# A change to a kernel

A Trainium2 kernel in Tile for eight cores. Each change is traced through the code before it is run; then its result is given, and at the end why.

## The inputs

From the reference program:

~~~python
D_MODEL = 1024
BATCH = 1
SEQ = 256
DEPTH = 1
HEAD_DIM = 64
BRANCH_HEADS = 6
BRANCH_WIDTH = BRANCH_HEADS * HEAD_DIM
N_BRANCH = 5
MOBA_BLOCK = 256
MOBA_TOPK = 3
MOBA_QCHUNK = 64
DILATED_GROUPS = ((128, 1), (512, 4), (2048, 16))
N_DIL_GROUPS = 3
BAND = 128
FOX_BLOCK = 128
GDN_CHUNK = 64
CONV_K = 4
MEM_LEN = 256
MEM_HEADS = 4
MEM_HEAD_DIM = BRANCH_WIDTH // MEM_HEADS
A_QKV = 3 * BRANCH_WIDTH
B_QK = 2 * N_DIL_GROUPS * BRANCH_WIDTH
B_V = BRANCH_WIDTH
C_QKV = 3 * BRANCH_WIDTH
C_F = BRANCH_HEADS
D_QKV = 3 * BRANCH_WIDTH
D_BETA = BRANCH_HEADS
D_DECAY = BRANCH_HEADS
E_Q = BRANCH_WIDTH
Z_W = N_BRANCH * BRANCH_WIDTH
MERGE_W = N_BRANCH * D_MODEL
IN_SPLIT_SIZES = (A_QKV, B_QK, B_V, C_QKV, C_F, D_QKV, D_BETA, D_DECAY, E_Q, Z_W, MERGE_W)
D_IN = A_QKV + B_QK + B_V + C_QKV + C_F + D_QKV + D_BETA + D_DECAY + E_Q + Z_W + MERGE_W
DEEPNORM_ALPHA = (2 * DEPTH) ** 0.25
DEEPNORM_BETA = (8 * DEPTH) ** -0.25
NEG = -1e30
LN_EPS = 1e-5
RMS_EPS = 1e-6
def setup_float32(seed: int = 0) -> dict:
    key = jax.random.key(0)
    ks = jax.random.split(key, 16)
    nrm = jax.random.normal
    x = nrm(ks[0], (BATCH, SEQ, D_MODEL), jnp.float32)
    mem = nrm(ks[1], (BATCH, MEM_LEN, D_MODEL), jnp.float32)
    mem_ln_g = 1.0 + 0.02 * nrm(ks[2], (D_MODEL,), jnp.float32)
    mem_ln_b = 0.02 * nrm(ks[3], (D_MODEL,), jnp.float32)
    w_in = nrm(ks[4], (DEPTH, D_MODEL, D_IN), jnp.float32) * D_MODEL ** -0.5
    b_in = 0.02 * nrm(ks[5], (DEPTH, D_IN), jnp.float32)
    conv_w = nrm(ks[6], (DEPTH, CONV_K, D_QKV), jnp.float32) * CONV_K ** -0.5
    a_log = jnp.log(jax.random.uniform(ks[7], (DEPTH, BRANCH_HEADS), jnp.float32, 1.0, 16.0))
    dt = jnp.exp(jax.random.uniform(ks[8], (DEPTH, BRANCH_HEADS), jnp.float32, np.log(1e-3), np.log(1e-1)))
    dt_bias = dt + jnp.log(-jnp.expm1(-dt))
    gdn_norm_w = 1.0 + 0.02 * nrm(ks[9], (DEPTH, HEAD_DIM), jnp.float32)
    w_mem_kv = nrm(ks[10], (DEPTH, D_MODEL, 2 * BRANCH_WIDTH), jnp.float32) * D_MODEL ** -0.5
    w_branch = nrm(ks[11], (DEPTH, N_BRANCH, BRANCH_WIDTH, D_MODEL), jnp.float32) * (BRANCH_WIDTH ** -0.5 * DEEPNORM_BETA)
    w_out = nrm(ks[12], (DEPTH, D_MODEL, D_MODEL), jnp.float32) * (D_MODEL ** -0.5 * DEEPNORM_BETA)
    ln_g = 1.0 + 0.02 * nrm(ks[13], (DEPTH, D_MODEL), jnp.float32)
    ln_b = 0.02 * nrm(ks[14], (DEPTH, D_MODEL), jnp.float32)
    return {'x': x, 'mem': mem, 'mem_ln_g': mem_ln_g, 'mem_ln_b': mem_ln_b, 'w_in': w_in, 'b_in': b_in, 'conv_w': conv_w, 'a_log': a_log, 'dt_bias': dt_bias, 'gdn_norm_w': gdn_norm_w, 'w_mem_kv': w_mem_kv, 'w_branch': w_branch, 'w_out': w_out, 'ln_g': ln_g, 'ln_b': ln_b}
def setup_float32(seed=0):
    import zlib
    import numpy as np
    out = dict(_drawn_inputs(seed))
    spreads = {}
    factors = {'mem': 5.7,
     'mem_ln_g': 8.0,
     'mem_ln_b': 24.464,
     'b_in': 8.0,
     'a_log': 2.93,
     'gdn_norm_w': 64.0,
     'w_mem_kv': 5.579,
     'ln_g': 7.523,
     'ln_b': 7.871}
    for name, (base, spread) in spreads.items():
        noise = np.random.default_rng([zlib.crc32(name.encode()), seed]).standard_normal(out[name].shape)
        drawn = base * np.exp(spread * noise) if base else spread * noise
        out[name] = jnp.asarray(drawn.astype(out[name].dtype))
    for name, factor in factors.items():
        out[name] = (out[name] * factor).astype(out[name].dtype)
    return out
def setup_inputs():
    return {k: jnp.asarray(v).astype(jnp.bfloat16) for k, v in setup_float32(0).items()}
~~~

## The kernel

This version passes the check below. Parts that the changes do not touch are left out, as marked.

~~~python
import contextlib
import numpy as np
import ml_dtypes
import concourse.bass as bass
from concourse import mybir
BF = mybir.dt.bfloat16
F16 = mybir.dt.float16
F32 = mybir.dt.float32
AF = mybir.ActivationFunctionType
ALU = mybir.AluOpType
AX = mybir.AxisListType
ET = mybir.EngineType
NEGM = -1e30
ALPHA = 2.0 ** 0.25
GROUPS = [list(range(8))]
ALL = ("core_a", "core_b", "hbm")
OFF_D = 4998
OFF_SM2 = 6150
OFF_EQ = 6162
OFF_Z = 6546
OFF_M = 8466
def input_shard_spec():
    return {"mem": (None, ALL, None), "w_branch": (None, None, None, ALL), "w_out": (None, ALL, None)}
# ... lines 24 to 40 left out
def kernel(tc, ins, outs, dbg=None):
    nc = tc.nc
    out = outs[0]
    V, A, P, T, SP = nc.vector, nc.scalar, nc.gpsimd, nc.tensor, nc.sync
# ... lines 45 to 51 left out
    with contextlib.ExitStack() as es:
# ... lines 53 to 57 left out
        def sb(shape, dt, name):
            return pool.tile(shape, dt, name=name)
        def psP(shape, dt=F32):
            return pP.tile(shape, dt, name="psP", tag="P")
        def psS(shape, dt=F32):
            return pS.tile(shape, dt, name="psS", tag="S")
        def psD(shape, dt=F32):
            return pD.tile(shape, dt, name="psD", tag="D")
        queued = []
        gate = []
        def last_of(engine):
            return next(i.name for i in reversed(list(nc.cur_bb.bb.instructions)) if i.engine == engine)
        def load(out, in_, window=5):
            ins_ = SP.dma_start(out=out, in_=in_).ins
            if gate:
                tc.add_manual_dep(ins_, gate.pop(), mybir.DependencyInfo(mybir.DependencyClass.Sync, mybir.DependencyReason.DATA), reason="load gate")
            if len(queued) >= window:
                tc.add_manual_dep(ins_, queued[-window], mybir.DependencyInfo(mybir.DependencyClass.Sync, mybir.DependencyReason.DATA), reason="load window")
            queued.append(ins_.name)
# ... lines 77 to 80 left out
        A.dma_start(out=x_t[1][:], in_=xv[:, 1])
        memr = sb([128, 256], BF, "memr")
        A.dma_start(out=memr[:], in_=ins["mem"][0].rearrange("s (q f) -> (s q) f", q=4))
        grp = sb([128, 128], F32, "grp")
        brow = sb([1, 36], BF, "brow")
        P.dma_start(out=brow[:, 0:24].rearrange("a (u c) -> a u c", u=2), in_=b_row[:, 4992:4992 + 2 * 1158].rearrange("a (u c) -> a u c", u=2)[:, :, 0:12])
        P.dma_start(out=brow[:, 24:30], in_=ins["a_log"][:, :])
        P.dma_start(out=brow[:, 30:36], in_=ins["dt_bias"][:, :])
        P.dma_start(out=grp[:], in_=tg_d[:, :])
# ... lines 90 to 96 left out
        P.affine_select(out=ident[:], in_=ident[:], pattern=[[-1, 128]], compare_op=ALU.is_equal, fill=0.0, base=0, channel_multiplier=1)
# ... lines 98 to 106 left out
        U = sb([128, 4, 128], F32, "U")
# ... lines 108 to 111 left out
        P.dma_start(out=cwr[0:4].rearrange("j (f c) -> j f c", f=3),
                    in_=ins["conv_w"][0].rearrange("j (f c) -> j f c", f=3)[:, :, ds(hd * 64, 64)])
        P.dma_start(out=cwr[4:5].rearrange("j (f c) -> j f c", f=3),
                    in_=b_row[:, OFF_D:OFF_D + 1152].rearrange("j (f c) -> j f c", f=3)[:, :, ds(hd * 64, 64)])
        P.dma_start(out=rowm[0:8], in_=ins["mem_ln_g"][:].rearrange("(k p) -> k p", p=128))
        P.dma_start(out=rowm[8:16], in_=ins["mem_ln_b"][:].rearrange("(k p) -> k p", p=128))
        P.affine_select(out=U[:, 0:2], in_=U[:, 0:2], pattern=[[0, 2], [1, 128]], compare_op=ALU.is_ge, fill=0.0, base=0, channel_multiplier=-1)
# ... lines 119 to 129 left out
        load(out=wf[1][:], in_=w_in[:, :, ds(o_up, 384)])
        bzr = sb([2, 128], BF, "bzr")
        def pool_rows():
            P.dma_start(out=rows[0:5], in_=b_row[0, OFF_M:OFF_M + 5120].rearrange("(n c) -> n c", n=5)[:, ds(pid * 128, 128)])
            P.dma_start(out=rows[5:7, 0:96], in_=b_row[0, OFF_EQ:OFF_EQ + 3840].rearrange("(n c) -> n c", n=2)[:, ds(he * 96, 96)])
            P.dma_start(out=bzr[0:1, 0:64], in_=b_row[:, OFF_D:OFF_D + 384][:, ds(hd * 64, 64)])
            P.dma_start(out=bzr[0:1, 64:128], in_=b_row[:, OFF_Z + 1152:OFF_Z + 1536][:, ds(hd * 64, 64)])
            P.dma_start(out=bzr[1:2, 0:64], in_=ins["gdn_norm_w"][:, :])
            P.dma_start(out=bzr[1:2, 64:128], in_=ins["gdn_norm_w"][:, :])
        wqz = sb([128, 8, 128], BF, "wqz")
        load(out=wqz[:, :, 0:64], in_=w_in[:, :, OFF_D:OFF_D + 384][:, :, ds(hd * 64, 64)])
        load(out=wqz[:, :, 64:128], in_=w_in[:, :, OFF_Z + 1152:OFF_Z + 1536][:, :, ds(hd * 64, 64)])
        tb_s = sb([128, 768], BF, "tb_s")
        load(out=tb_s[:], in_=tb_d[:, :])
        catd, catp = tb_s[:, 0:384], tb_s[:, 384:768]
        wkvm = ins["w_mem_kv"][0].rearrange("(k p) c -> p k c", p=128)
        wE = [sb([128, 8, 96], BF, f"wE{i}") for i in range(4)]
        load(out=wE[2][:], in_=wkvm[:, :, 0:384][:, :, ds(he * 96, 96)])
        wM = [sb([128, 8, 128], BF, f"wM{n}") for n in range(5)]
        def load_m(n):
            load(out=wM[n][:], in_=w_in[:, :, OFF_M + 1024 * n:OFF_M + 1024 * n + 1024][:, :, ds(pid * 128, 128)])
        wbrE = sb([96, 4, 128], BF, "wbrE")
        wbr = sb([96, 4, 4, 128], BF, "wbr")
        wout = sb([128, 1024], BF, "wout")
        xr = sb([128, 256], BF, "xr")
        lng = sb([128, 2, 256], BF, "lng")
        ones = sb([128, 256], BF, "ones")
        V.memset(ones[:], 1.0)
        hk = sb([128, 259], BF, "hk")
        V.memset(hk[:, 0:3], 0.0)
        hq = sb([64, 259], BF, "hq")
        V.memset(hq[:, 0:3], 0.0)
        Fs = sb([128, 8, 256], BF, "Fs")
        V.memset(Fs[:, 6:8], 0.0)
        mhalf = sb([128, 2], F32, "mhalf")
        V.memset(mhalf[:], -0.5)
        phalf = sb([128, 2], F32, "phalf")
        V.memset(phalf[:], 0.5)
        Fr = sb([128, 8, 256], BF, "Fr")
        memg = sb([128, 8, 8, 32], F16, "memg")
        mems = sb([128, 8, 32], F16, "mems")
        oS = sb([128, 3, 256], BF, "oS")
        ogA = sb([128, 4, 2, 256], BF, "ogA")
        ogB = sb([128, 4, 256], BF, "ogB")
        oEs = sb([96, 128], BF, "oEs")
        oER = sb([96, 8, 128], BF, "oER")
        oDs = sb([64, 256], BF, "oDs")
        ogD = sb([128, 4, 256], BF, "ogD")
        Oe = [sb([128, 1024], BF, f"Oe{t}") for t in range(2)]
        Zr = sb([128, 8, 256], BF, "Zr")
        fin = sb([128, 256], BF, "fin")
        finR = sb([128, 8, 256], BF, "finR")
        cc = es.enter_context(tc.collective(
            replica_groups=GROUPS,
            shared_outs=[Fr[:], memg[:], ogA[:], ogB[:], oER[:], ogD[:], Zr[0:64], Zr[64:128], finR[:]],
            sems=9))
        sF, sMm, sO, sO2, sE, sD, sZ0, sZ1, sFin = cc.sems
        mst = sb([128, 2], F32, "mst")
        mag = sb([128, 4], F32, "mag")
        mn = sb([128, 256], F16, "mn")
        colm = sb([128, 16], F32, "colm")
        def dummies(n):
            pwarm = psD([128, 256])
            for _ in range(n):
                T.matmul(pwarm[:], lhsT=warm[:, 0:128], rhs=warm[:], start=True, stop=True)
        mjunk = sb([128, 256], BF, "mjunk")
        V.tensor_reduce(out=mst[:, 0:1], in_=memr[:], axis=AX.X, op=ALU.add)
        V.scalar_tensor_tensor(out=mjunk[:], in0=memr[:], scalar=1.0, in1=memr[:], op0=ALU.mult, op1=ALU.mult, accum_out=mst[:, 1:2])
        dummies(14)
        xT = sb([128, 8, 256], BF, "xT")
        for t in range(2):
            px = [psP([128, 4, 128], BF), psS([128, 4, 128], BF)]
            for k in range(8):
                T.transpose(px[k // 4][:, k % 4, :], x_t[t][:, 128 * k:128 * k + 128], ident[:])
            V.tensor_copy(out=xT[:, 0:4, 128 * t:128 * t + 128], in_=px[0][:])
            A.copy(out=xT[:, 4:8, 128 * t:128 * t + 128], in_=px[1][:])
        dummies(6)
        pool_rows()
        Um = sb([128, 2, 128], F32, "Um")
        P.tensor_copy(out=Um[:, 0], in_=U[:, 0])
        P.tensor_scalar(out=Um[:, 1], in0=U[:, 0], scalar1=-1.0, scalar2=None, op0=ALU.add)
        identh = sb([128, 128], F16, "identh")
        V.tensor_copy(out=identh[:], in_=ident[:])
        def mem_stats():
            pms = psD([128, 2])
            T.matmul(pms[:], lhsT=grp[:], rhs=mst[:], start=True, stop=True)
            V.tensor_copy(out=mag[:, 0:2], in_=pms[:])
            V.tensor_tensor(out=mag[:, 2:3], in0=mag[:, 0:1], in1=mag[:, 0:1], op=ALU.mult)
            V.scalar_tensor_tensor(out=mag[:, 3:4], in0=mag[:, 1:2], scalar=1e-5, in1=mag[:, 2:3], op0=ALU.add, op1=ALU.subtract)
            P.tensor_tensor(out=mag[:, 3:4], in0=mag[:, 3:4], in1=mhalf[:, 0:1], op=ALU.pow)
        def mem_norm():
            V.tensor_scalar(out=mn[:], in0=memr[:], scalar1=mag[:, 0:1], scalar2=mag[:, 3:4], op0=ALU.subtract, op1=ALU.mult)
            pcm = psD([128, 16])
            T.matmul(pcm[:], lhsT=rowm[:], rhs=ident[0:16, 0:16], start=True, stop=True)
            V.tensor_copy(out=colm[:], in_=pcm[:])
            pmt = psD([128, 2, 128], F16)
            for t in range(2):
                T.transpose(pmt[:, t, :], mn[:, 128 * t:128 * t + 128], identh[:])
            mt = sb([128, 8, 32], F32, "mt")
            def kqs(ap):
                return ap.rearrange("p (q t) -> p t q", t=2).unsqueeze(3).to_broadcast([128, 2, 4, 32])
            V.tensor_tensor(out=mt[:].rearrange("p (q t) s -> p t q s", t=2), in0=pmt[:].rearrange("p t (s q) -> p t q s", q=4), in1=kqs(colm[:, 0:8]), op=ALU.mult)
            P.tensor_tensor(out=mems[:], in0=mt[:], in1=colm[:, 8:16].unsqueeze(2).to_broadcast([128, 8, 32]), op=ALU.add)
            cc.remote_dma_broadcast_einops(memg[:], mems[:], remote_sem=sMm, repeat="R p k s -> S p R k s")
            cc.wait_inc(sMm, 16, acquire=[memg[:]])
        cwT = sb([128, 2, 5], F32, "cwT")
        col = sb([128, 7], F32, "col")
        colf = sb([128, 6], F32, "colf")
        colz = sb([128, 2], F32, "colz")
        G = sb([128, 2, 2], F32, "G")
        Et = sb([128, 384], F32, "Et")
        def pair():
            return psD([128, 2, 128]), psD([128, 2, 128])
        def split_copy(dst, src):
            A.copy(out=dst[:, 0:2], in_=src[0][:])
            V.tensor_copy(out=dst[:, 2:4], in_=src[1][:])
        def gdn():
# ... lines 247 to 258 left out
            V.scalar_tensor_tensor(out=W2[:], in0=S4[:, :, 0:4:2], scalar=-1.0, in1=S4[:, :, 0:4:2], op0=ALU.mult, op1=ALU.max)
            A.activation(out=W2[:], in_=W2[:], func=AF.Exp, scale=-1.0)
            A.activation(out=W2[:], in_=W2[:], func=AF.Ln, bias=1.0)
            R2 = sb([128, 2, 2], F32, "R2")
            V.tensor_scalar(out=R2[:, :, 0], in0=S4[:, :, 0], scalar1=-1.0, scalar2=0.0, op0=ALU.mult, op1=ALU.max)
            V.tensor_scalar(out=R2[:, :, 1], in0=S4[:, :, 2], scalar1=0.0, scalar2=None, op0=ALU.max)
            ea = sb([128, 2, 2], F32, "ea")
            A.activation(out=ea[:, :, 0], in_=S4[:, :, 3], func=AF.Exp)
            A.activation(out=ea[:, :, 1], in_=S4[:, :, 1], func=AF.Exp, scale=-1.0)
            A.preload_act_table_set("exp_and_others")
            pcw = psD([128, 2, 5])
# ... lines 270 to 296 left out
            thD = sb([128, 256], F32, "thD")
            A.activation(out=thD[:], in_=pcv[:], func=AF.Tanh, scale=0.5)
            ngc = sb([128, 3], F32, "ngc")
            V.tensor_scalar(out=ngc[:, 0:2], in0=pg[:, 0:2], scalar1=-1.0, scalar2=None, op0=ALU.mult)
            V.tensor_tensor(out=ngc[:, 2:3], in0=pg[:, 2:3], in1=ngc[:, 0:1], op=ALU.add)
            A.activation(out=Et[:, 0:128], in_=pE[:, 0:128], func=AF.Exp, bias=ngc[:, 0:1])
            A.activation(out=Et[:, 128:256], in_=pE[:, 128:256], func=AF.Exp, bias=ngc[:, 2:3])
            A.activation(out=Et[:, 256:384], in_=pE[:, 256:384], func=AF.Exp, bias=ngc[:, 1:2])
            beta = sb([128, 2], F32, "beta")
            V.tensor_scalar(out=beta[:], in0=ea[:, :, 1], scalar1=1.0, scalar2=None, op0=ALU.add)
# ... lines 307 to 332 left out
            NT = sb([128, 384], BF, "NT")
# ... lines 334 to 336 left out
            def bc2(m):
                return m.unsqueeze(1).to_broadcast([128, 2, 128])
            NN = sb([128, 4, 128], BF, "NN")
# ... lines 340 to 343 left out
            for t in range(2):
                T.transpose(pn[:, t, :], NN[:, 2 + t, :], ident[:])
            A.copy(out=NN[:, 0:2, :], in_=pn[:])
            P1 = sb([128, 4, 128], BF, "P1")
            for l in range(3):
                P.tensor_tensor(out=Bt[:, l], in0=NTd, in1=bc2(lvm[l]), op=ALU.mult)
            yield
            def square(N_, name):
                p = pair()
                for h in range(2):
                    for t in range(2):
                        T.matmul(p[h][:, t, :], lhsT=N_[:, 2 - 2 * h + t, :], rhs=N_[:, 2 * h + t, :], start=True, stop=True)
                d = sb([128, 4, 128], BF, name)
                yield
                split_copy(d, p)
                return d
            def prod(Pm, N_, name):
                p = pair()
                T.matmul(p[0][:], lhsT=ident[:], rhs=Pm[:, 0:2], start=True, stop=False)
                for t in range(2):
                    T.matmul(p[0][:, t, :], lhsT=Pm[:, 2 + t, :], rhs=N_[:, t, :], start=False, stop=(t == 1))
                for t in range(2):
                    T.matmul(p[1][:, t, :], lhsT=N_[:, t, :], rhs=Pm[:, 2 + t, :], start=True, stop=True)
                d = sb([128, 4, 128], BF, name)
                yield
                A.copy(out=d[:, 0:2], in_=p[0][:])
                V.tensor_tensor(out=d[:, 2:4], in0=p[1][:], in1=Pm[:, 2:4], op=ALU.add)
                return d
# ... lines 372 to 386 left out
            except StopIteration as e_:
                P4 = e_.value
            N8 = sb([128, 2, 128], BF, "N8")
            A.copy(out=N8[:], in_=p8[:])
            yield
            X = yield from prod(P4, N8, "X16")
            yield
            for l in range(3):
                py = [psD([128, 128]), psD([128, 128])]
                Y = sb([128, 2, 128], BF, f"Y{l}")
                for t in range(2):
                    T.matmul(py[t][:], lhsT=Bt[:, l, t, :], rhs=X[:, t, :], start=True, stop=True)
                yield
                A.copy(out=Y[:, 0], in_=py[0][:])
                V.tensor_copy(out=Y[:, 1], in_=py[1][:])
                yield
                Xn = sb([128, 4, 128], BF, f"X{l}")
                if l < 2:
# ... lines 405 to 410 left out
                    yield
                    A.copy(out=Xn[:, 0:2], in_=pz[0][:])
                    V.tensor_tensor(out=Xn[:, 2:4], in0=pz[1][:], in1=X[:, 2:4], op=ALU.add)
                else:
# ... lines 415 to 418 left out
                    yield
                    A.copy(out=Xn[:, 2], in_=pz[0][:])
                    V.tensor_tensor(out=Xn[:, 3], in0=pz[1][:], in1=X[:, 3], op=ALU.add)
                X = Xn
# ... lines 423 to 447 left out
            for t in range(2):
                A.activation(out=junk[:, t], in_=po[:, t], func=AF.Square, accum_out=so[:, t:t + 1])
            V.tensor_copy(out=Osb[:], in_=po[:])
            V.scalar_tensor_tensor(out=so[:], in0=so[:], scalar=1.0 / 64, in1=eq[:], op0=ALU.mult, op1=ALU.add)
# ... lines 452 to 458 left out
            V.tensor_tensor(out=oDs[:], in0=poT[:], in1=st_["zb"][:], op=ALU.mult)
            cc.remote_dma_broadcast_einops(ogD[:], oDs[:], remote_sem=sD, repeat="R (p j) s -> S (R p) j s", sizes=dict(p=16))
            cc.wait_inc(sD, 16, acquire=[ogD[:]])
            yield
        acc = sb([128, 256], BF, "acc")
        tg = sb([128, 5, 256], F32, "tg")
        st_ = {}
        def fill():
            def proj(ps, w, rhs, yld=True):
                for k in range(8):
                    T.matmul(ps, lhsT=w[:, k, :], rhs=rhs(k), start=(k == 0), stop=(k == 7))
                    if k == 3 and yld:
                        yield
                yield
# ... lines 473 to 482 left out
            zd = sb([128, 256], F32, "zd")
            A.activation(out=zd[64:128], in_=pq[64:128], func=AF.Identity, bias=colz[64:128, 0:1])
            yield
            kT, vT, cj, sv = st_["kT"], st_["vT"], st_["cj"], st_["sv"]
# ... lines 487 to 491 left out
            for t in range(2):
                A.activation(out=bv[:, t, :], in_=pv[:, t, :], func=AF.Copy, scale=sv[:, t:t + 1])
            st_["bv"] = bv
            pcq = psP([64, 256])
# ... lines 496 to 498 left out
            tq = sb([64, 256], F32, "tq")
            A.activation(out=tq[:], in_=pcq[:], func=AF.Tanh, scale=0.5)
            zt = sb([128, 256], F32, "zt")
            A.activation(out=zt[64:128], in_=zd[64:128], func=AF.Tanh, scale=0.5)
            P.tensor_scalar(out=zt[64:128], in0=zt[64:128], scalar1=1.0, scalar2=None, op0=ALU.add)
            P.tensor_tensor(out=zt[64:128], in0=zt[64:128], in1=zd[64:128], op=ALU.mult)
# ... lines 505 to 507 left out
            pkE = psP([96, 256])
            yield from proj(pkE[:].rearrange("p (r s) -> p r s", r=8), wE[2], lambda k: memg[:, :, k, :])
            sqq = sb([64, 256], BF, "sqq")
            V.tensor_tensor(out=sqq[:], in0=qT[:], in1=qT[:], op=ALU.mult)
            yield
            kE = sb([96, 256], F16, "kE")
            A.copy(out=kE[:], in_=pkE[:])
            pqE = psP([96, 128])
            yield from proj(pqE[:], wE[0], lambda k: xT[:, k, ds(qt * 128, 128)], False)
# ... lines 517 to 524 left out
            AT = sb([128, 384], BF, "AT")
# ... lines 526 to 539 left out
            PE_ = sb([128, 256], BF, "PE_")
            A.activation(out=PE_[:], in_=pSE[:], func=AF.Exp, bias=smE[:, 0:1], accum_out=smE[:, 1:2])
            pvT = psP([96, 256])
            yield from proj(pvT[:].rearrange("p (r s) -> p r s", r=8), wE[3], lambda k: memg[:, :, k, :])
            vTE = sb([96, 256], BF, "vTE")
            A.copy(out=vTE[:], in_=pvT[:])
            V.reciprocal(out=smE[:, 1:2], in_=smE[:, 1:2])
            dgE = sb([128, 128], BF, "dgE")
# ... lines 548 to 558 left out
            tE = sb([96, 128], F32, "tE")
            A.activation(out=tE[:], in_=zE[:], func=AF.Tanh, scale=0.5)
            ptE = psP([128, 2, 128])
            for m in range(2):
                T.matmul(ptE[:, m, :], lhsT=PE_[:, 128 * m:128 * m + 128], rhs=dgE[:], start=True, stop=True)
            yield
            PTE = sb([128, 2, 128], BF, "PTE")
            A.copy(out=PTE[:], in_=ptE[:])
            V.scalar_tensor_tensor(out=zE[:], in0=tE[:], scalar=1.0, in1=zE[:], op0=ALU.add, op1=ALU.mult)
            yield
# ... lines 569 to 572 left out
            V.tensor_tensor(out=oEs[:], in0=poE[:], in1=zE[:], op=ALU.mult)
            cc.remote_dma_broadcast_einops(oER[:], oEs[:], remote_sem=sE, repeat="R p f -> S p R f")
            cc.wait_inc(sE, 16, acquire=[oER[:]])
        def merges():
            for n in (4, 0, 2, 1, 3):
                yield from merge(n)
        def attend():
            Vn = sb([128, 3, 2, 64], BF, "Vn")
            tz = sb([128, 3, 256], F32, "tz")
            gz = sb([128, 3, 256], BF, "gz")
            bq = [Fr[0:64, 1 + g, :] for g in range(3)]
            bk = [Fr[0:64, 4 + g, :] for g in range(3)]
            nmB = sb([128, 3], F32, "nmB")
            smB = sb([128, 3], F32, "smB")
            PB = sb([128, 3, 3, 128], BF, "PB")
            def scores(ps, q, k, forget):
                T.matmul(ps[:, 0:128], lhsT=q[:, 0:128], rhs=k[:, 0:128], start=True, stop=False)
                T.matmul(ps[:, 128:384], lhsT=q[:, 128:256], rhs=k[:, 0:256], start=False, stop=False)
                if forget:
                    T.matmul(ps[:, 0:256], lhsT=G[:, 0, 0:1].to_broadcast([128, 128]), rhs=Um[:].rearrange("p a c -> p (a c)"), start=False, stop=False)
                    T.matmul(ps[:, 256:384], lhsT=G[:, 1, 0:1].to_broadcast([128, 128]), rhs=U[:, 0], start=False, stop=False)
                T.matmul(ps[:, 0:128], lhsT=ident[:], rhs=catd[:, 0:128], start=False, stop=False)
                T.matmul(ps[:, 256:384], lhsT=ident[:], rhs=catd[:, 0:128], start=False, stop=True)
            def norm_diag(n, sums, engine=None):
                rs = sb([128, 2], F32, f"rs{n}")
                V.reciprocal(out=rs[:], in_=sums)
                dg = sb([128, 2, 128], BF, f"dg{n}")
                for t in range(2):
                    if engine is None:
                        V.tensor_scalar(out=dg[:, t], in0=ident[:], scalar1=rs[:, t:t + 1], scalar2=0.5, op0=ALU.mult, op1=ALU.mult)
                    else:
                        engine.tensor_scalar(out=dg[:, t], in0=ident[:], scalar1=rs[:, t:t + 1], scalar2=0.5, op0=ALU.mult, op1=ALU.mult)
                return dg
            def transp(blocks, dg):
                pt = psS([128, 384])
                for b, (t, parts) in enumerate(blocks):
                    for i, ap in enumerate(parts):
                        T.matmul(pt[:, 128 * b:128 * b + 128], lhsT=ap, rhs=dg[:, t], start=(i == 0), stop=(i == len(parts) - 1))
                return pt
            def tcopy(n, pt, copy):
                PT = sb([128, 384], BF, f"PT{n}")
                copy(out=PT[:], in_=pt[:])
                return PT
            def value(n, PT):
                po_ = psS([128, 256])
                T.matmul(po_[64:128, :], lhsT=Vn[:, n, 0, :], rhs=PT[:, 0:256], start=True, stop=False)
                T.matmul(po_[64:128, 128:256], lhsT=Vn[:, n, 1, :], rhs=PT[:, 256:384], start=False, stop=True)
                return po_
            def gated(n, po_):
                V.tensor_tensor(out=oS[64:128, (0, 2, 1)[n], :], in0=po_[64:128, :], in1=gz[64:128, n, :], op=ALU.mult)
            def tri(Pm):
                return [(0, [Pm[:, 0:128]]), (1, [Pm[:, 128:256]]), (1, [Pm[:, 256:384]])]
            def bscore(b, ps):
                qi, ki = ((0, 0), (1, 0), (1, 1))[b]
                for g in range(3):
                    T.matmul(ps[:, g, :], lhsT=bq[g][:, 128 * qi:128 * qi + 128], rhs=bk[g][:, 128 * ki:128 * ki + 128], start=(g == 0), stop=False)
                T.matmul(ps[:], lhsT=ident[:], rhs=(catp if b == 1 else catd).rearrange("p (g c) -> p g c", g=3), start=False, stop=True)
            def bmax(b, ps):
                V.tensor_reduce(out=nmB[:, b:b + 1], in_=ps[:], axis=AX.XY, op=ALU.max, negate=True)
            def bexp(b, ps):
                c = min(b, 1)
                A.activation(out=PB[:, b], in_=ps[:], func=AF.Exp, scale=0.125, bias=nmB[:, c:c + 1], accum_out=smB[:, b:b + 1])
            def maxes(n, ps):
                nm = sb([128, 2], F32, f"nm{n}")
                V.tensor_reduce(out=nm[:, 0:1], in_=ps[:, 0:128], axis=AX.X, op=ALU.max, negate=True)
                V.tensor_reduce(out=nm[:, 1:2], in_=ps[:, 128:384], axis=AX.X, op=ALU.max, negate=True)
                V.tensor_scalar(out=nm[:], in0=nm[:], scalar1=0.125, scalar2=None, op0=ALU.mult)
                return nm
            def exps(n, ps, nm):
                Pm = sb([128, 384], BF, f"Pm{n}")
                sm = sb([128, 2], F32, f"sm{n}")
                A.activation(out=Pm[:, 0:128], in_=ps[:, 0:128], func=AF.Exp, scale=0.125, bias=nm[:, 0:1], accum_out=sm[:, 0:1])
                A.activation(out=Pm[:, 128:384], in_=ps[:, 128:384], func=AF.Exp, scale=0.125, bias=nm[:, 1:2], accum_out=sm[:, 1:2])
                return Pm, sm
            def gate_z(n):
                P.tensor_scalar(out=tz[64:128, n], in0=tz[64:128, n], scalar1=1.0, scalar2=None, op0=ALU.add)
                P.tensor_tensor(out=gz[64:128, n], in0=tz[64:128, n], in1=Fr[64:128, 5 + n, :], op=ALU.mult)
            psA = psS([128, 384])
            scores(psA, Fr[64:128, 0, :], Fr[64:128, 1, :], False)
            yield
            nmA = maxes(0, psA)
            A.activation(out=tz[64:128], in_=Fr[64:128, 5:8, :], func=AF.Tanh, scale=0.5)
            for n in (0, 2, 1):
                gate_z(n)
            psC = psS([128, 384])
            scores(psC, Fr[64:128, 2, :], Fr[64:128, 3, :], True)
            yield
            PmA, smA = exps(0, psA, nmA)
            nmC = maxes(2, psC)
            psB = [psS([128, 3, 128])]
            bscore(0, psB[0])
            yield
            PmC, smC = exps(2, psC, nmC)
            bmax(0, psB[0])
            V.tensor_scalar(out=nmB[:, 0:1], in0=nmB[:, 0:1], scalar1=0.125, scalar2=None, op0=ALU.mult)
            dgA = norm_diag(0, smA[:])
            psB.append(psS([128, 3, 128]))
            bscore(1, psB[1])
            yield
            bexp(0, psB[0])
            bmax(1, psB[1])
            dgC = norm_diag(2, smC[:], P)
            psB.append(psS([128, 3, 128]))
            bscore(2, psB[2])
            yield
            bmax(2, psB[2])
            V.tensor_tensor(out=nmB[:, 1:2], in0=nmB[:, 1:2], in1=nmB[:, 2:3], op=ALU.min)
            V.tensor_scalar(out=nmB[:, 1:2], in0=nmB[:, 1:2], scalar1=0.125, scalar2=None, op0=ALU.mult)
            yield
            bexp(1, psB[1])
            bexp(2, psB[2])
            pvt = psS([128, 2, 2, 64], BF)
            for n, slot in ((0, 0), (1, 7)):
                for t in range(2):
                    T.transpose(pvt[:, n, t, :], Fr[0:64, slot, 128 * t:128 * t + 128], ident[0:64, 0:64])
            yield
            V.tensor_copy(out=Vn[:, 0:2], in_=pvt[:])
            pvt2 = psS([128, 2, 64], BF)
            for t in range(2):
                T.transpose(pvt2[:, t, :], Fr[64:128, 4, 128 * t:128 * t + 128], ident[64:128, 64:128])
            yield
            V.tensor_copy(out=Vn[:, 2], in_=pvt2[:])
            V.tensor_tensor(out=smB[:, 1:2], in0=smB[:, 1:2], in1=smB[:, 2:3], op=ALU.add)
            ptA = transp(tri(PmA), dgA)
            yield
            PTA = tcopy(0, ptA, A.copy)
            ptC = transp(tri(PmC), dgC)
            yield
            PTC = tcopy(2, ptC, V.tensor_copy)
            voA = value(0, PTA)
            yield
            gated(0, voA)
            voC = value(2, PTC)
            yield
            gated(2, voC)
            cc.remote_dma_broadcast_einops(ogA[:], oS[64:128, 0:2], remote_sem=sO, repeat="R (p j) n s -> S (R p) j n s", sizes=dict(p=16))
            cc.wait_inc(sO, 16, acquire=[ogA[:]])
            dgB = norm_diag(1, smB[:, 0:2])
            yield
            ptB = transp([(0, [PB[:, 0, g] for g in range(3)]), (1, [PB[:, 1, g] for g in range(3)]), (1, [PB[:, 2, g] for g in range(3)])], dgB)
            yield
            PTB = tcopy(1, ptB, A.copy)
            yield
            voB = value(1, PTB)
            yield
            gated(1, voB)
            cc.remote_dma_broadcast_einops(ogB[:], oS[64:128, 2], remote_sem=sO2, repeat="R (p j) s -> S (R p) j s", sizes=dict(p=16))
            cc.wait_inc(sO2, 16, acquire=[ogB[:]])
        bMf = sb([128, 5], F32, "bMf")
        def merge(n):
            if n == 4:
                V.tensor_scalar(out=bMf[:], in0=col[:, 0:5], scalar1=0.5, scalar2=None, op0=ALU.mult)
            pg = psD([128, 256])
            for k in range(8):
                T.matmul(pg[:], lhsT=wM[n][:, k, :], rhs=xT[:, k, :], start=(k == 0), stop=(k == 7))
                if k == 3:
                    yield
            yield
            A.activation(out=tg[:, n], in_=pg[:], func=AF.Tanh, scale=0.5, bias=bMf[:, n:n + 1])
        def fields(u, g):
            pf = (psP if (3 * u + g) % 2 == 0 else psS)([128, 256])
            for k in range(8):
                T.matmul(pf[:], lhsT=wf[u][:, k, 128 * g:128 * g + 128], rhs=xT[:, k, :], start=(k == 0), stop=(k == 7))
                if k == 3:
                    yield
            yield
            for h in range(2):
                dst, src, b = Fs[64 * u:64 * u + 64, 2 * g + h], pf[64 * h:64 * h + 64], colf[64 * h:64 * h + 64, 3 * u + g:3 * u + g + 1]
                if g % 2 == 0:
                    A.activation(out=dst, in_=src, func=AF.Identity, bias=b)
                else:
                    V.tensor_scalar(out=dst, in0=src, scalar1=b, scalar2=None, op0=ALU.add)
            yield
        def first():
            f00 = fields(0, 0)
            next(f00)
            pcf = psD([128, 6])
            T.matmul(pcf[:], lhsT=rowf[:], rhs=ident[0:6, 0:6], start=True, stop=True)
            V.tensor_copy(out=colf[:], in_=pcf[:])
            yield
            yield from f00
            yield from fields(0, 1)
            mem_stats()
            yield from fields(0, 2)
            yield from fields(1, 0)
            mem_norm()
            yield from fields(1, 1)
            yield from fields(1, 2)
            gate.append(last_of(ET.Activation))
            cc.remote_dma_broadcast_einops(Fr[:], Fs[:], remote_sem=sF, rearrange="R p S f -> S p R f")
            cc.wait_inc(sF, 16, acquire=[Fr[:]])
            load(out=wE[0][:], in_=w_in[:, :, OFF_EQ:OFF_EQ + 384][:, :, ds(he * 96, 96)])
            load(out=wE[3][:], in_=wkvm[:, :, 384:768][:, :, ds(he * 96, 96)])
            load(out=wE[1][:], in_=w_in[:, :, OFF_Z + 1536:OFF_Z + 1920][:, :, ds(he * 96, 96)])
            load_m(4)
            load(out=wbrE[:], in_=ins["w_branch"][0, 4].rearrange("(h d) c -> d h c", d=96))
            load_m(0)
            load_m(2)
            load(out=wbr[:].rearrange("p n j c -> p n (j c)"), in_=ins["w_branch"][0, 0:4].rearrange("n (p j) c -> p n (j c)", j=4))
            load_m(1)
            load(out=wout[:], in_=ins["w_out"][0])
            load_m(3)
            for t in range(2):
                load(out=xr[64 * t:64 * t + 64], in_=ins["x"][0, 128 * t:128 * t + 128].rearrange("s (q f) -> (s q) f", q=4)[ds(pid * 64, 64), :])
            for i, nm_ in enumerate(("ln_g", "ln_b")):
                load(out=lng[:, i], in_=ins[nm_][0].rearrange("(q f) -> q f", q=4).unsqueeze(0).to_broadcast([32, 4, 256]))
            yield from fill()
        streams = dict(G=gdn(), F=first(), A=attend(), M=merges())
        order = "GGGFFGFFGFFGFFGFFGFFGFFGFF" + "GFGF" * 4 + "GAGF" * 3 + "GAGFM" + "GAFM" * 30
        for n in order:
            if n == "d":
                if streams:
                    dummies(2)
            elif n in streams and next(streams[n], "end") == "end":
                del streams[n]
        assert not streams
        gn = sb([128, 5, 256], F32, "gn")
        ogs = {0: lambda j: ogA[0:96, j, 0, :], 2: lambda j: ogA[0:96, j, 1, :], 1: lambda j: ogB[0:96, j, :], 3: lambda j: ogD[0:96, j, :]}
        gB = sb([128, 256], BF, "gB")
        def branch(n):
            py = psD([128, 256])
            dst = gB[:] if n == 1 else gn[:, n]
            if n == 4:
                for h in range(4):
                    T.matmul(py[:], lhsT=wbrE[:, h, :], rhs=oER[:, 2 * h:2 * h + 2, :].rearrange("p a b -> p (a b)"), start=(h == 0), stop=(h == 3))
            else:
                for j in range(4):
                    T.matmul(py[:], lhsT=wbr[:, n, j, :], rhs=ogs[n](j), start=(j == 0), stop=(j == 3))
            V.scalar_tensor_tensor(out=dst, in0=tg[:, n], scalar=1.0, in1=py[:], op0=ALU.add, op1=ALU.mult)
        acc2 = sb([128, 256], F32, "acc2")
        branch(3)
        branch(0)
        V.tensor_tensor(out=acc2[:], in0=gn[:, 3], in1=gn[:, 0], op=ALU.add)
        branch(2)
        V.tensor_tensor(out=acc2[:], in0=acc2[:], in1=gn[:, 2], op=ALU.add)
        branch(4)
        branch(1)
        V.tensor_tensor(out=acc[:], in0=acc2[:], in1=gn[:, 4], op=ALU.add)
        pw = [[psP([128, 512]), psP([128, 512])], [psS([128, 512]), psS([128, 512])]]
        def out_proj(y, first):
            for t in range(2):
                for h in range(2):
                    T.matmul(pw[t][h][:], lhsT=y[:, 128 * t:128 * t + 128], rhs=wout[:, 512 * h:512 * h + 512], start=first, stop=not first)
        out_proj(acc, True)
        out_proj(gB, False)
        for t, sZ in enumerate((sZ0, sZ1)):
            A.copy(out=Oe[t][:, 0:512], in_=pw[t][0][:])
            V.tensor_copy(out=Oe[t][:, 512:1024], in_=pw[t][1][:])
            cc.remote_dma_broadcast_einops(Zr[64 * t:64 * t + 64], Oe[t][:], remote_sem=sZ, rearrange="R (S p) (q f) -> S (p q) R f", sizes=dict(q=4))
            cc.wait_inc(sZ, 16, acquire=[Zr[64 * t:64 * t + 64]])
        dummies(12)
        xa = sb([128, 256], F32, "xa")
        V.tensor_scalar(out=xa[:], in0=xr[:], scalar1=ALPHA, scalar2=None, op0=ALU.mult)
        pz = psD([128, 256])
        for r in range(8):
            T.matmul(pz[:], lhsT=ident[:], rhs=Zr[:, r, :], start=(r == 0), stop=(r == 7))
        zf = sb([128, 256], F32, "zf")
        st = sb([128, 2], F32, "st")
        V.scalar_tensor_tensor(out=zf[:], in0=pz[:], scalar=0.5, in1=xa[:], op0=ALU.mult, op1=ALU.add, accum_out=st[:, 0:1])
        zsq = sb([128, 256], F32, "zsq")
        V.scalar_tensor_tensor(out=zsq[:], in0=zf[:], scalar=1.0, in1=zf[:], op0=ALU.mult, op1=ALU.mult, accum_out=st[:, 1:2])
        pst = psD([128, 2])
        T.matmul(pst[:], lhsT=grp[:], rhs=st[:], start=True, stop=True)
        mv = sb([128, 4], F32, "mv")
        V.tensor_copy(out=mv[:, 0:2], in_=pst[:])
        V.tensor_tensor(out=mv[:, 2:3], in0=mv[:, 0:1], in1=mv[:, 0:1], op=ALU.mult)
        V.scalar_tensor_tensor(out=mv[:, 3:4], in0=mv[:, 1:2], scalar=1e-5, in1=mv[:, 2:3], op0=ALU.add, op1=ALU.subtract)
        P.tensor_tensor(out=mv[:, 3:4], in0=mv[:, 3:4], in1=mhalf[:, 0:1], op=ALU.pow)
        V.scalar_tensor_tensor(out=zf[:], in0=zf[:], scalar=mv[:, 0:1], in1=lng[:, 0], op0=ALU.subtract, op1=ALU.mult)
        V.scalar_tensor_tensor(out=fin[:], in0=zf[:], scalar=mv[:, 3:4], in1=lng[:, 1], op0=ALU.mult, op1=ALU.add)
        cc.remote_dma_broadcast_einops(finR[:], fin[:], remote_sem=sFin, repeat="R p f -> S p R f")
        cc.wait_inc(sFin, 16, acquire=[finR[:]])
        for t in range(2):
            (SP if t == 0 else A).dma_start(
                out=out[0, 128 * t:128 * t + 128, :].rearrange("(r p) (q f) -> r (p q) f", r=8, q=4).rearrange("r m f -> m r f"),
                in_=finR[64 * t:64 * t + 64])
        if dbg is not None:
            dbg(nc, locals())
~~~

## The check

Each version is built for the chip and then run in the instruction-level simulator with its race detector on. The run must end, and the outputs must be finite and agree with the reference within bounds. A version can fail by a data race, a semaphore race, a deadlock, NaN or inf, wrong values, a read of memory that it has not written, or a refusal by the build. The simulator fills memory that was never written with NaN and refuses most reads of bytes that still belong to an earlier tile. Tile gives a tile its slot at its first write; tiles of one tag take their slots in the order in which the code first writes them, while other ready work may be reordered; a deadlock over slots is found when the kernel is built. The race detector takes semaphore waits and drains, with what follows from them, as order. Queue order serves between TensorE's matmuls and transposes, except in the row-tile case below; on another engine it does not order a compute instruction's write after an earlier compute instruction's read, whatever the distance. It also counts as data races, when nothing orders them, two engines on one PSUM bank and 32-partition quadrant, reads included; two matmuls from different row tiles of one tiling mode into one bank and quadrant; and two Pool instructions in which different Q7 cores both read or both write the same 16 partitions, the cores being counted from each operand's start partition. A wait on an engine's compute instruction covers its earlier compute instructions. Most reads of SBUF or PSUM bytes last written under another tensor's name are refused, padding included.

## Change 1, to the kernel above

~~~diff
--- before.py
+++ after.py
@@ -181,9 +181,9 @@
         finR = sb([128, 8, 256], BF, "finR")
         cc = es.enter_context(tc.collective(
             replica_groups=GROUPS,
-            shared_outs=[Fr[:], memg[:], ogA[:], ogB[:], oER[:], ogD[:], Zr[0:64], Zr[64:128], finR[:]],
-            sems=9))
-        sF, sMm, sO, sO2, sE, sD, sZ0, sZ1, sFin = cc.sems
+            shared_outs=[Fr[0:64], Fr[64:128], memg[:], ogA[:], ogB[:], oER[:], ogD[:], Zr[0:64], Zr[64:128], finR[:]],
+            sems=10))
+        sF0, sF1, sMm, sO, sO2, sE, sD, sZ0, sZ1, sFin = cc.sems
         mst = sb([128, 2], F32, "mst")
         mag = sb([128, 4], F32, "mag")
         mn = sb([128, 256], F16, "mn")
@@ -647,55 +647,64 @@
             def gate_z(n):
                 P.tensor_scalar(out=tz[64:128, n], in0=tz[64:128, n], scalar1=1.0, scalar2=None, op0=ALU.add)
                 P.tensor_tensor(out=gz[64:128, n], in0=tz[64:128, n], in1=Fr[64:128, 5 + n, :], op=ALU.mult)
-            psA = psS([128, 384])
-            scores(psA, Fr[64:128, 0, :], Fr[64:128, 1, :], False)
-            yield
-            nmA = maxes(0, psA)
-            A.activation(out=tz[64:128], in_=Fr[64:128, 5:8, :], func=AF.Tanh, scale=0.5)
-            for n in (0, 2, 1):
-                gate_z(n)
-            psC = psS([128, 384])
-            scores(psC, Fr[64:128, 2, :], Fr[64:128, 3, :], True)
-            yield
-            PmA, smA = exps(0, psA, nmA)
-            nmC = maxes(2, psC)
             psB = [psS([128, 3, 128])]
             bscore(0, psB[0])
             yield
-            PmC, smC = exps(2, psC, nmC)
             bmax(0, psB[0])
             V.tensor_scalar(out=nmB[:, 0:1], in0=nmB[:, 0:1], scalar1=0.125, scalar2=None, op0=ALU.mult)
-            dgA = norm_diag(0, smA[:])
             psB.append(psS([128, 3, 128]))
             bscore(1, psB[1])
             yield
             bexp(0, psB[0])
             bmax(1, psB[1])
-            dgC = norm_diag(2, smC[:], P)
             psB.append(psS([128, 3, 128]))
             bscore(2, psB[2])
             yield
             bmax(2, psB[2])
             V.tensor_tensor(out=nmB[:, 1:2], in0=nmB[:, 1:2], in1=nmB[:, 2:3], op=ALU.min)
             V.tensor_scalar(out=nmB[:, 1:2], in0=nmB[:, 1:2], scalar1=0.125, scalar2=None, op0=ALU.mult)
-            yield
-            bexp(1, psB[1])
-            bexp(2, psB[2])
             pvt = psS([128, 2, 2, 64], BF)
             for n, slot in ((0, 0), (1, 7)):
                 for t in range(2):
                     T.transpose(pvt[:, n, t, :], Fr[0:64, slot, 128 * t:128 * t + 128], ident[0:64, 0:64])
             yield
+            bexp(1, psB[1])
+            bexp(2, psB[2])
             V.tensor_copy(out=Vn[:, 0:2], in_=pvt[:])
+            yield
+            psA = psS([128, 384])
+            scores(psA, Fr[64:128, 0, :], Fr[64:128, 1, :], False)
+            V.tensor_tensor(out=smB[:, 1:2], in0=smB[:, 1:2], in1=smB[:, 2:3], op=ALU.add)
+            dgB = norm_diag(1, smB[:, 0:2])
+            yield
+            nmA = maxes(0, psA)
+            A.activation(out=tz[64:128], in_=Fr[64:128, 5:8, :], func=AF.Tanh, scale=0.5)
+            for n in (1, 0, 2):
+                gate_z(n)
+            ptB = transp([(0, [PB[:, 0, g] for g in range(3)]), (1, [PB[:, 1, g] for g in range(3)]), (1, [PB[:, 2, g] for g in range(3)])], dgB)
+            yield
+            PTB = tcopy(1, ptB, V.tensor_copy)
+            PmA, smA = exps(0, psA, nmA)
+            psC = psS([128, 384])
+            scores(psC, Fr[64:128, 2, :], Fr[64:128, 3, :], True)
+            yield
+            nmC = maxes(2, psC)
+            voB = value(1, PTB)
+            yield
+            PmC, smC = exps(2, psC, nmC)
+            dgA = norm_diag(0, smA[:])
             pvt2 = psS([128, 2, 64], BF)
             for t in range(2):
                 T.transpose(pvt2[:, t, :], Fr[64:128, 4, 128 * t:128 * t + 128], ident[64:128, 64:128])
             yield
             V.tensor_copy(out=Vn[:, 2], in_=pvt2[:])
-            V.tensor_tensor(out=smB[:, 1:2], in0=smB[:, 1:2], in1=smB[:, 2:3], op=ALU.add)
             ptA = transp(tri(PmA), dgA)
+            dgC = norm_diag(2, smC[:])
             yield
             PTA = tcopy(0, ptA, A.copy)
+            gated(1, voB)
+            cc.remote_dma_broadcast_einops(ogB[:], oS[64:128, 2], remote_sem=sO2, repeat="R (p j) s -> S (R p) j s", sizes=dict(p=16))
+            cc.wait_inc(sO2, 16, acquire=[ogB[:]])
             ptC = transp(tri(PmC), dgC)
             yield
             PTC = tcopy(2, ptC, V.tensor_copy)
@@ -707,17 +716,6 @@
             gated(2, voC)
             cc.remote_dma_broadcast_einops(ogA[:], oS[64:128, 0:2], remote_sem=sO, repeat="R (p j) n s -> S (R p) j n s", sizes=dict(p=16))
             cc.wait_inc(sO, 16, acquire=[ogA[:]])
-            dgB = norm_diag(1, smB[:, 0:2])
-            yield
-            ptB = transp([(0, [PB[:, 0, g] for g in range(3)]), (1, [PB[:, 1, g] for g in range(3)]), (1, [PB[:, 2, g] for g in range(3)])], dgB)
-            yield
-            PTB = tcopy(1, ptB, A.copy)
-            yield
-            voB = value(1, PTB)
-            yield
-            gated(1, voB)
-            cc.remote_dma_broadcast_einops(ogB[:], oS[64:128, 2], remote_sem=sO2, repeat="R (p j) s -> S (R p) j s", sizes=dict(p=16))
-            cc.wait_inc(sO2, 16, acquire=[ogB[:]])
         bMf = sb([128, 5], F32, "bMf")
         def merge(n):
             if n == 4:
@@ -743,6 +741,10 @@
                 else:
                     V.tensor_scalar(out=dst, in0=src, scalar1=b, scalar2=None, op0=ALU.add)
             yield
+        def send_fields(u):
+            lo, hi = 64 * u, 64 * u + 64
+            cc.remote_dma_broadcast_einops(Fr[lo:hi], Fs[lo:hi], remote_sem=(sF0, sF1)[u], rearrange="R p S f -> S p R f")
+            cc.wait_inc((sF0, sF1)[u], 16, acquire=[Fr[lo:hi]])
         def first():
             f00 = fields(0, 0)
             next(f00)
@@ -754,13 +756,13 @@
             yield from fields(0, 1)
             mem_stats()
             yield from fields(0, 2)
+            send_fields(0)
             yield from fields(1, 0)
             mem_norm()
             yield from fields(1, 1)
             yield from fields(1, 2)
             gate.append(last_of(ET.Activation))
-            cc.remote_dma_broadcast_einops(Fr[:], Fs[:], remote_sem=sF, rearrange="R p S f -> S p R f")
-            cc.wait_inc(sF, 16, acquire=[Fr[:]])
+            send_fields(1)
             load(out=wE[0][:], in_=w_in[:, :, OFF_EQ:OFF_EQ + 384][:, :, ds(he * 96, 96)])
             load(out=wE[3][:], in_=wkvm[:, :, 384:768][:, :, ds(he * 96, 96)])
             load(out=wE[1][:], in_=w_in[:, :, OFF_Z + 1536:OFF_Z + 1920][:, :, ds(he * 96, 96)])
@@ -778,7 +780,7 @@
                 load(out=lng[:, i], in_=ins[nm_][0].rearrange("(q f) -> q f", q=4).unsqueeze(0).to_broadcast([32, 4, 256]))
             yield from fill()
         streams = dict(G=gdn(), F=first(), A=attend(), M=merges())
-        order = "GGGFFGFFGFFGFFGFFGFFGFFGFF" + "GFGF" * 4 + "GAGF" * 3 + "GAGFM" + "GAFM" * 30
+        order = "GGGFFFGFFGFFGFFGFFGAFFG" + "AFFG" * 3 + "AFG" * 2 + "AGFG" * 3 + "GAFM" * 30
         for n in order:
             if n == "d":
                 if streams:
@@ -800,21 +802,22 @@
                     T.matmul(py[:], lhsT=wbr[:, n, j, :], rhs=ogs[n](j), start=(j == 0), stop=(j == 3))
             V.scalar_tensor_tensor(out=dst, in0=tg[:, n], scalar=1.0, in1=py[:], op0=ALU.add, op1=ALU.mult)
         acc2 = sb([128, 256], F32, "acc2")
-        branch(3)
-        branch(0)
-        V.tensor_tensor(out=acc2[:], in0=gn[:, 3], in1=gn[:, 0], op=ALU.add)
-        branch(2)
-        V.tensor_tensor(out=acc2[:], in0=acc2[:], in1=gn[:, 2], op=ALU.add)
-        branch(4)
-        branch(1)
-        V.tensor_tensor(out=acc[:], in0=acc2[:], in1=gn[:, 4], op=ALU.add)
         pw = [[psP([128, 512]), psP([128, 512])], [psS([128, 512]), psS([128, 512])]]
         def out_proj(y, first):
             for t in range(2):
                 for h in range(2):
                     T.matmul(pw[t][h][:], lhsT=y[:, 128 * t:128 * t + 128], rhs=wout[:, 512 * h:512 * h + 512], start=first, stop=not first)
+        branch(3)
+        branch(1)
+        V.tensor_tensor(out=acc2[:], in0=gn[:, 3], in1=gB[:], op=ALU.add)
+        branch(4)
+        V.tensor_tensor(out=acc[:], in0=acc2[:], in1=gn[:, 4], op=ALU.add)
         out_proj(acc, True)
-        out_proj(gB, False)
+        branch(0)
+        branch(2)
+        acc3 = sb([128, 256], BF, "acc3")
+        V.tensor_tensor(out=acc3[:], in0=gn[:, 0], in1=gn[:, 2], op=ALU.add)
+        out_proj(acc3, False)
         for t, sZ in enumerate((sZ0, sZ1)):
             A.copy(out=Oe[t][:, 0:512], in_=pw[t][0][:])
             V.tensor_copy(out=Oe[t][:, 512:1024], in_=pw[t][1][:])
~~~

### Trace

1. Hunks in order.
 - Shared outputs: `Fr[:]` becomes `Fr[0:64], Fr[64:128]`; `sems` goes 9 to 10; `sF` becomes `sF0, sF1`.
 - `attend`: branch B first, then A and C. It reorders tiles of tag "S", moves `smB`, `dgB`, `PTB`, `gated(1)` and the ogB send; `dgC` moves from Pool to Vector, `PTB` from ScalarE to Vector.
 - New `send_fields(u)`; `first` calls it for u=0 after `fields(0, 2)` and for u=1 at the old place.
 - `order`: new interleaving, with A entering during F.
 - Tail: `pw` is named earlier; branches run 3,1,4,0,2; new `acc3`; `out_proj(acc3, False)` replaces gB.

2. Semaphores and shared outputs. Ten names are unpacked from ten semaphores, and there are ten entries in `shared_outs`. A search for a leftover `sF` finds none, since both old uses are replaced. Each of sF0 and sF1 has one broadcast and one `wait_inc(..., 16, ...)`, so no other stream's increments can meet either wait. The count 16 also serves half-height receivers such as `Zr[0:64]`, so 64 partitions need no other number.

3. Send of the lower half. Who has written `Fs[0:64]` by then? `fields(0, g)` writes slots 2g and 2g+1 for g=0,1,2, that is 0 to 5, on partitions 0:64; `V.memset(Fs[:, 6:8], 0.0)` writes 6 and 7. So all 8 slots are written. `fields(1, g)` writes `Fs[64:128]` later, disjoint from what the DMA reads. The receive lands in `Fr[0:64]` and the second in `Fr[64:128]`; together they fill what the old single send filled. A source at partition 64 is also what `oS[64:128, 0:2]` uses.

4. Does any read of Fr come before its receive in code order? F calls: 1 ends at `first`'s own yield; 2 and 3 finish f00; 4-6 are fields(0,1); 7-9 fields(0,2); 10 runs `send_fields(0)` and begins fields(1,0); 13 begins fields(1,1); 16 begins fields(1,2); 18 makes its copies; 19 runs `send_fields(1)`.
 The first part of `order` has 3+2+2+2+2 = 11 F before the first A. A1 is `bscore(0)` on `Fr[0:64]`, after F10. FF gives 13; "AFFG"*3 gives A2, F15, A3, F17, A4, F19. A4 transposes `Fr[0:64, slot]`, still the lower half. "AFG"*2 gives A5, F20, A6, F21. A6 is the first reader of `Fr[64:128]` (psA), after F19. `tz` is in A7, psC in A8, pvt2 in A10. Every read follows its acquire.

5. The gate. `last_of(ET.Activation)` runs in F19, directly after F18 with nothing between. F18 is fields(1,2), g=2, even, so its copies are ScalarE activations. The gate names that copy as before. No attend ScalarE work slips in between.

6. PSUM tag "S". The pool size is left out; the tail holds two S tiles at once, so at least two slots. Assume two. First writes from F10 on: fields(1,0), psB0 (A1), psB1 (A2), psB2 (A3), fields(1,2) (F16), pvt (A4), psA (A6), ptB (A7), psC (A8), voB (A9), pvt2 (A10), ptA (A11), ptC (A12), voA, voC.
 - psB1 can take the slot of the finished fields(0,1) or fields(1,0).
 - psB2 needs a release from psB0: `bexp(0)` is issued before it in A3.
 - At F16 psB1 and psB2 are live. fields(1,2) must wait for `bexp(1)`, which the code writes only in A5. Is that a cycle? `bexp(1)` needs `nmB[:,1:2]`, hence `bmax(2)`, hence `bscore(2)`, whose tile comes earlier in the tag, and `Fr[0:64]`, received through sF0. By data, none needs fields(1,2), sF1 or pvt. If Tile may schedule `bexp(1)` ahead of fields(1,2)'s copies on ScalarE, the chain drains.
 - pvt then needs `bexp(2)` or fields(1,2)'s copies: by data, again no cycle.
 - psA needs fields(1,2)'s copies or pvt's Vn copy. psA reads `Fr[64:128]`, which needs fields(1,2) complete and sent; that lies earlier in tag order.

7. Later S tiles. At psC (A8), psA and ptB are live; their last readers `exps(0)` and `PTB` are written just before. voB takes the other slot. pvt2 follows `exps(2)`, which frees psC. ptA takes pvt2's slot after the `Vn[:, 2]` copy, while voB lives until `gated(1, voB)` in A12. ptC follows that. `gated(1)` needs `gz[:,1]` and voB only. With two slots this runs.

8. Cross-core waits. The sF1 send on a core now depends, through the slot in step 6, on having received sF0. sF0 sends need fields(0,*) and nothing that waits for a peer's sF1, so every core reaches them. The order is the same program on all cores. No ring of waits forms.

9. Data inside attend. `bexp(1)` and `bexp(2)` (A5) follow the min and scale of `nmB` (A4). The `smB` add (A6) follows both; `dgB` follows the add. ptB (A7) reads `PB` and dgB, both earlier. voB (A9) reads `Vn[:, 1]` from A5 and PTB from A8. `gate_z` order (1,0,2) has all three after tz in A7. dgA (A10) follows smA (A8); dgC (A11) follows smC (A10); ptC (A12) follows dgC. `Vn[:, 2]` (A11) precedes value(2). `oS` index `(0, 2, 1)[1]` is 2, which the ogB send reads after `gated(1)`.

10. Row tiles. bscore starts at row 0 and scores at row 64, both K=64. Could they meet in one bank? A slot passes from one tile to the next through a reader on another engine, which is a semaphore wait, so pvt's transposes and psA's matmuls are ordered. pvt2 uses only rows 64:128. Inside one tile the sequences are unchanged.

11. Moved engines. `norm_diag(2, smC[:])` now uses `V.tensor_scalar` with SBUF operands starting at partition 0. `tcopy(1, ptB, V.tensor_copy)` reads PSUM and writes SBUF, both legal: the Trainium skill's PSUM page lets VectorE read PSUM, and Pool cannot. Of the moved instructions, Pool only loses work.

12. Values made by gdn and needed earlier. psC needs `G`, `Um`, `U`: at A8, 16 G calls have run, against 21 at the old place. `st_["kT"]` in fill is reached at F23, with 17 G calls in either order. `col` for merge(4) is read with 21 G and 25 F calls. The writers lie in left-out lines, so these cannot be closed by a printed line. `U` and `Um` are written before the streams start.

13. End of `order`. A has 39 turns and attend needs well under 20. M has 30; merges has 10 yields. G falls from 56 to 50 and F from 58 to 54; the visible generators suggest fewer than these, but parts of gdn and fill are left out.

14. Tail. branch(3), (1), (4) write gn3, gB, gn4; acc = 3+1+4. branch(0), (2) write gn0, gn2; acc3 = 0+2. All five branches are counted once. `acc` opens the four pw groups with start=True; `acc3` closes them with start=False. Could branch(0) or (2) disturb the open groups in between? As the PSUM page states, a first matmul clears bits only in its own bank; those use psD tiles, and live tiles never share a bank. Two S and two P tiles are needed, as before. acc2 reads fp32 and bf16 inputs, both converted to fp32 inside VectorE. acc3 adds 512 bytes per partition.

15. Weighing. No printed line yields a race, a cycle or a wrong operand. With two S slots, the riskiest new access is fields(1,2) taking one still held by psB1; `bexp(1, psB[1])` frees it and by data depends only on the lower half. The remaining doubt is the use of G, st_ and col in step 12. The forecast is a pass.

Verdict before the run: it passes the check (chance of passing: 77 in 100).

### Result

The version passed the check.

## Why change 1 passed

A near version read memory that it had not written, or went out of bounds:

~~~text
concourse.bass_interp.WorkerFailure: Worker process crashed during simulation: 1 (exit code 1), 2 (exit code 1), 3 (exit code 1), 4 (exit code 1), 5 (exit code 1), 6 (exit code 1), 7 (exit code 1), 8 (exit code 1)
Worker 1 raised RuntimeError: Attempt to read data for sbuf tensor Fr_223 (id: 46) accessed memory that's uninitialized
(The other workers' errors are in this exception's `raised`, and on stderr.)
~~~

From that version to this one:

~~~diff
--- before.py
+++ after.py
@@ -781,5 +781,5 @@
             yield from fill()
         streams = dict(G=gdn(), F=first(), A=attend(), M=merges())
-        order = "GGGFFFGFFGFFGFFGFFGAFFG" + "AFG" * 4 + "AGFG" * 3 + "GAFM" * 30
+        order = "GGGFFFGFFGFFGFFGFFGAFFG" + "AFFG" * 3 + "AFG" * 2 + "AGFG" * 3 + "GAFM" * 30
         for n in order:
             if n == "d":
~~~

The riskiest point is where `attend` first reads the upper half: `scores(psA, Fr[64:128, 0, :], Fr[64:128, 1, :], False)`, on A's sixth turn. The `cc.wait_inc` here executes nothing. It makes later-written reads of `Fr[64:128]` wait for the count, and no earlier-written ones, so the emission order of the streams decides.

`send_fields(1)` is written on F's nineteenth turn. The passing order has 11 F turns before the first A, then 13. `"AFFG" * 3` brings 19 by the end of the turn group holding A4, and `"AFG" * 2` brings 20 before A6. So the receive precedes the read, and the lower half, sent on F10, precedes A1.

The near version's `"AFG" * 4` yields 14, 15, 16 and 17 F turns after A2 to A5. A6 therefore emits the `psA` matmuls with only 17 turns done, two before `send_fields(1)`. A7's tanh of `Fr[64:128, 5:8, :]` comes with 18 and is also early. No acquire has yet been declared for those bytes and nothing else writes them, so the read finds never-written memory, as the message says of `Fr_223`. It does not name the instruction; the first read, `psA`, is likely. The rule rests on the tool's declared-wait behaviour and the message.

On a chip. No chip run of this version is shown, and a pass in the simulator leaves that open.

The trace in hindsight. Step 4 decided it: its turn counts (11, 13, 19 at F19, A6 after F20) recount correctly, and the last two are what the near version breaks. Step 5's "as before" is not shown: in the old order a G turn stood between F18 and F19, so the old gate could have named a ScalarE instruction of `gdn`. That has no part in this fault. Recounted too: 16 G turns before A8 against 21, 21 G and 25 F at the first M, totals 50 and 54.

Step 6 assumed two S slots, as the pool size is left out. Step 12 left open the use of `G`, `st_` and `col`, and step 13 the turns needed by `gdn` and `fill`. The passing run shows that none of these fails in the simulator; it does not give the pool's size.

To carry over. When a receive is split and a consumer stream is interleaved earlier, count the generator turns: each `cc.wait_inc` must be written before the first read of its part, because it orders no read written before it.
